# A change to a kernel

A Trainium2 kernel in raw Bass. Each change is traced through the code before it is run; then its result is given, and at the end why.

## The inputs

From the reference program:

~~~python
D_MODEL = 1024
BATCH = 1
SEQ = 512
DEPTH = 1
D_CONV = 1024
CONV_WIDTH = 31
RWKV_HEAD = 64
RWKV_HEADS = D_MODEL // RWKV_HEAD
D_RWKV = RWKV_HEADS * RWKV_HEAD
DECAY_LORA = 64
AAA_LORA = 64
TS_WIDTH = 3 * D_RWKV + DECAY_LORA + AAA_LORA
SPLITS = (D_CONV, 2 * D_CONV, 3 * D_CONV, 3 * D_CONV + TS_WIDTH, 3 * D_CONV + TS_WIDTH + D_RWKV, 3 * D_CONV + TS_WIDTH + D_RWKV + D_MODEL)
D_IN = 3 * D_CONV + TS_WIDTH + D_RWKV + 2 * D_MODEL
RWKV_SPLITS = (D_RWKV, 2 * D_RWKV, 3 * D_RWKV, 3 * D_RWKV + DECAY_LORA)
RMS_EPS = 1e-6
LN_EPS = 1e-5
GN_EPS = 64e-5
L2_EPS = 1e-12
DEPTH_2 = 2
CHUNK = 64
N_META = 16
Q_BLOCK = 128
N_A = max(1, DEPTH_2 // 2)
N_B = DEPTH_2 - N_A
N_HEADS = 8
A_HEAD_DIM = D_MODEL // N_HEADS
A_KV_HEADS = 2
IDX_HEADS = 8
IDX_DIM = 64
TOPK_MAX = 256
A_Q = N_HEADS * A_HEAD_DIM
A_KV = A_KV_HEADS * A_HEAD_DIM
A_IDXQ = IDX_HEADS * IDX_DIM
A_IN = A_Q + 2 * A_KV + A_IDXQ + IDX_DIM + IDX_HEADS
B_HEAD_DIM = D_MODEL // (2 * N_HEADS)
def setup_inputs(seed=0):
    out = dict(first_inputs(seed))
    for name, value in second_inputs(seed + 1).items():
        if name != "x":
            out[name + "_2"] = value
    return out
def setup_inputs(seed=0):
    import zlib
    import numpy as np
    out = dict(_drawn_inputs(seed))
    spreads = {}
    factors = {'ada_b': 3.27,
     'conv_b': 7.898,
     'conv_ln_b': 8.0,
     'rwkv_w2': 7.831,
     'rwkv_a0': 3.773,
     'rwkv_gn_b': 7.48,
     'qn_a_2': 5.697,
     'kn_a_2': 5.196,
     'lam_q1_2': 4.857,
     'lam_k1_2': 4.694,
     'lam_q2_2': 6.633,
     'conv_b_2': 4.414,
     'kn_b_2': 3.287,
     'qn_b_2': 3.739,
     'subln_b_2': 2.695}
    for name, (base, spread) in spreads.items():
        noise = np.random.default_rng([zlib.crc32(name.encode()), seed]).standard_normal(out[name].shape)
        drawn = base * np.exp(spread * noise) if base else spread * noise
        out[name] = __import__('jax').numpy.asarray(drawn.astype(out[name].dtype))
    for name, factor in factors.items():
        out[name] = (out[name] * factor).astype(out[name].dtype)
    return out
~~~

## The kernel

This version passes the check below. Parts that the changes do not touch are left out, as marked.

~~~python
from contextlib import ExitStack
from itertools import chain
import math
import numpy as np
import concourse.bass as bass
from concourse import mybir
F32 = mybir.dt.float32
F32R = mybir.dt.float32r
ALU = mybir.AluOpType
ACT = mybir.ActivationFunctionType
P = 128
S = 512
T = 528
HT = 264
# ... lines 15 to 18 left out
LOW = -3.0e38
LAM_INIT = 0.8 - 0.6 * math.exp(-0.3)
NRAW, NSPL = 5, 3
ON_POOL = ("w_in", "a_in", "out", "a_out", "b_out", "conv_out")
BEFORE = "pffftpfffftpfffffpfffffpftffffff"
# ... lines 24 to 29 stand in the diff
    for name, n in [("c", 8), ("ada_b", 24), ("norm_g", 8), ("conv_k", 31 * 8), ("conv_b", 8),
# ... lines 31 to 41 left out
CI, CONE, CBLK, CPAIR, CLEV = 0, 128, 256, 384, 512
CEYE2 = CLEV + 6 * 64
CSCAN = CEYE2 + 64
CEPS = CSCAN + 512
NC = CEPS + 8
EPS = (1e-6, 1e-5, 64e-5)
# ... lines 48 to 55 left out
def plan_units():
    units = []
# ... lines 58 to 86 left out
    for j in range(8):
# ... lines 88 to 99 stand in the diff
        for j in range(8):
            for k0, nk in ((0, 8), (8, 8), (16, 6)):
                units.append((f"down{layer}", j * P, k0, nk))
    return units
SIGNALS = {
# ... lines 105 to 130 left out
    "dve_out": "y mm conv_add conv_sum mean conv_centred conv_sq conv_normed conv_gated y2 gated mixed m x2",
# ... lines 132 to 138 stand in the diff
    "lo_pool": "lo_pool",
# ... lines 140 to 156 left out
    def at(self, step, *key):
        assert not self.known or (step, *key) in self.value, (step, key)
        return self.sems[SIGNAL_OF[step]], self.value.get((step, *key), 1)
class Waits:
    def __init__(self, engine):
        self.engine, self.seen = engine, {}
    def wait_ge(self, sem, value):
        if self.seen.get(id(sem), 0) < value:
            self.seen[id(sem)] = value
            self.engine.wait_ge(sem, value)
# ... lines 167 to 169 left out
def build(nc, wall, xT, vecs, consts, onehot, relt, lora, metaT, outT, gdram, odram):
    ctx = ExitStack()
    with ctx:
        tally = Tally(lambda name: ctx.enter_context(nc.semaphore("s_" + name)))
        up, at = tally.up, tally.at
# ... lines 175 to 179 left out
        def grid(t, k):
            return t.rearrange("p (k n) -> p k n", k=k)
        PS = ctx.enter_context(nc.psum_tensor("PS", [P, 8, 512], F32))
# ... lines 183 to 196 left out
        con = keep("con", NC)
# ... lines 198 to 201 left out
        def col(name, j=0):
            return vec[:, VEC[name] + j:VEC[name] + j + 1]
        def cst(first, n=128, parts=P):
            return con[0:parts, first:first + n]
        epscol = {x: con[:, CEPS + n:CEPS + n + 1] for n, x in enumerate(EPS)}
        ident, ones, blk = cst(CI), cst(CONE), cst(CBLK)
# ... lines 208 to 214 left out
        sq0 = grid(sb("sq", z1 + 16384, 2 * S), 2)
        acc0 = sb("acc", z1 + 20480, S)
# ... lines 217 to 240 left out
        AM, PQ = parts(tmp("AM", 1024)), parts(tmp("PQ", 1024))
# ... lines 242 to 256 left out
        rowsof = [slice(0, 64), slice(64, 128)]
# ... lines 258 to 275 left out
        HOFF = room - base - 8 * T * 4
        H = grid(sb("H", HOFF, 8 * T), 8)
# ... lines 278 to 283 left out
        NOFF = HOFF - 2 * 8 * T * 4
        m = [top]
        def blockmem(name, cols, dt=F32, parts=P):
            t = sb(name, m[0], cols, dt, parts)
            m[0] += (cols * 4 + 31) // 32 * 32
            assert m[0] <= NOFF, name
            return t
        nhi, nlo = grid(sb("nhi", NOFF, 8 * T, F32R), 8), grid(sb("nlo", NOFF + 8 * T * 4, 8 * T, F32R), 8)
        sq = grid(blockmem("sq3", 2 * T), 2)
        acc, rstd = blockmem("acc3", 536), blockmem("rstd3", 536)
# ... lines 294 to 305 left out
        vT = blockmem("vT", T)
        Vk = grid(blockmem("Vk", 5 * 256), 5)
# ... lines 308 to 311 left out
        PTa = [grid(blockmem("PT", 5 * P), 5)]
        stt_a = blockmem("stt", 64)
# ... lines 314 to 320 stand in the diff
        for layer in range(2):
# ... lines 322 to 327 left out
        olo_b = grid(sb("olo_b", m[0], 8 * T, F32R), 8)
        kB = grid(blockmem("kB", 8 * T), 8)
        Vb = grid(blockmem("Vb", 5 * 1024), 5)
        ohi_b = grid(sb("ohi_b", m[0], 8 * T, F32R), 8)
        qB = grid(blockmem("qB", 8 * T), 8)
        Lb = grid(blockmem("Lb", 6 * T), 6)
# ... lines 334 to 339 stand in the diff
            if n <= 512:
                return [(PS[:, b, 0:n], 0, n)]
            return [(PS[:, b, 0:HT], 0, HT), (PS[:, b + 1, 0:HT], HT, HT)]
        def psv(n, b):
            return PS[:, b, 0:n] if n <= 512 else PS[:, b:b + 2, 0:HT]
        def sv(ap, n):
            return ap if n <= 512 else ap.rearrange("p (a n) -> p a n", a=2)
        def rows_of(i):
            return (0, 16, 16) if i == 4 else (16 + P * i, P, WIDTH[i])
        def tz(h, i):
            return TZ[0:16, h, 400:416] if i == 4 else TZ[:, h, T - WIDTH[i]:T]
        units = plan_units()
        NU = len(units)
        offs, slot, LO = [], [], []
        n = s = 0
        for what, _, _, nk in units:
# ... lines 356 to 363 left out
        banks = {}
# ... lines 365 to 370 left out
        class Count:
            def __init__(self):
                self.next, self.done = 0, 0
            def take(self):
                while units[self.next][0] == "ada":
                    self.next += 1
                self.next += 1
                return self.next - 1
            def ahead(self, upto):
                was, self.done = self.done, max(self.done, min(upto, NU))
                return range(was, self.done)
        def run(order, **parts):
            for name in order:
                next(parts[name], None)
# ... lines 385 to 390 stand in the diff
        def turned_by(name, n):
            return (("b_PT_act" if name == "b" and n % 2 == 0 else name + "_PT"), n)
        def attention_steps():
            return [(h, i) for h in range(8) for i in (3, 2, 1, 0, 4)]
        def tensor(e):
            on = Waits(e)
            count = Count()
            def product(what, hi_, lo_, outs, rhs=None, start=True, stop=True, k0=0, order=None):
                i = count.take()
                assert units[i][0] == what, (i, units[i], what)
                nk, cuts = units[i][3], (whi[slot[i]], wlo[slot[i]])
                on.wait_ge(*at("hi", i))
                for k in range(nk):
                    if k:
# ... lines 405 to 411 stand in the diff
                        for n, (out, lo, w) in enumerate(outs):
                            q = e.matmul(out, cuts[a][:, k * P:(k + 1) * P], (hi_, lo_)[b][:, kr, lo:lo + w],
                                         start=start and k == 0 and a == b == 0, stop=stop and k == nk - 1 and a == 1)
                    if k == nk - 1:
                        q.then_inc(*up("unit", i))
# ... lines 417 to 501 left out
                def turn(name, src, *then):
                    b = bank((name, j), *then)
                    for t in range(4):
                        q = e.transpose(PS[:, b, t * P:(t + 1) * P], src(t), ident)
                    q.then_inc(*up("turned", name, j))
# ... lines 507 to 682 left out
            def bank_free(b, *then):
                for step in free2[b]:
                    on.wait_ge(*at(*step))
                free2[b] = then
            later = []
            def flush():
                while later:
                    later.pop(0)()
            def sums(src, n, b, mat):
                for out, lo, w in halves(n, b):
                    q = e.matmul(out, mat, src[:, lo:lo + w], start=True, stop=True)
                return q
# ... lines 695 to 733 left out
            def select():
                on.wait_ge(*at("ki"))
                for i in range(4):
# ... lines 737 to 746 left out
                        yield
# ... lines 748 to 757 stand in the diff
                normed("a_in", ("ka_raw", k), beside=sel)
                head_norm("ka", k, ones)
            for k in range(2):
# ... lines 761 to 767 stand in the diff
            for _ in sel:
                pass
            def attention(name, maps, qk, values, head, PT, Ls):
                flush()
                steps = attention_steps()
# ... lines 773 to 836 left out
            def qk_a(h, s, n):
                if n % 5 == 0:
# ... lines 839 to 851 stand in the diff
                for j in range(22):
                    for n in range(2):
                        normed(f"up{layer}", ("U", layer, j, n), (lambda k: on.wait_ge(*at(rhs, k))) if j == n == 0 else None)
                residual(f"down{layer}", f"ffn{layer}", fhi[layer], flo[layer], f"f{layer}", 3, last=layer == 1)
            residual("a_out", "res_a", ohi_a, olo_a, "oa")
            ffn(0, "res_a_n")
# ... lines 858 to 896 stand in the diff
        def scalar(e):
            on = Waits(e)
            count = Count()
# ... lines 900 to 904 left out
            def act(out, src, func, **kw):
                if func in (ACT.Ln, ACT.Exp):
                    log_exp()
                elif func in (ACT.Sigmoid, ACT.Silu, ACT.Tanh):
                    table[0] = func
                return e.activation(out, src, func, **kw)
# ... lines 911 to 919 left out
            def passed():
                ahead(count.take() + 3)
# ... lines 922 to 925 left out
            def power(dst, n, b, scale, eps, log, rsqrt):
                log_exp()
                act(sv(dst[:, 0:n], n), psv(n, b), ACT.Ln, scale=scale, bias=epscol[eps]).then_inc(*up(*log))
                on.wait_ge(*at(*log))
                act(dst[:, 0:n], dst[:, 0:n], ACT.Exp, scale=-0.5).then_inc(*up(*rsqrt))
# ... lines 931 to 1135 left out
            def flush():
                while later:
                    later.pop(0)()
            def normed(beside=None):
                if beside:
                    for _ in range(7):
                        next(beside, None)
                passed()
                flush()
# ... lines 1145 to 1171 left out
            act(kiT[64:128, :], kiT[0:64, :], ACT.Copy).then_inc(*up("ki"))
# ... lines 1173 to 1175 left out
            act(wtok[:, :, :], grid(PS[:, 4, 0:32], 4), ACT.Copy).then_inc(*up("wtok"))
            def select():
                for i in range(4):
                    q0, nq, w = rows_of(i)
                    for h in range(8):
# ... lines 1181 to 1183 left out
                        act(sv(rel[:, h % 2, 0:w], w), psv(w, (4, 6)[h % 2]), ACT.Relu, scale=0.125).then_inc(*up("rel", i, h))
                        yield
# ... lines 1186 to 1201 stand in the diff
            a_last = count.next - 1
            for _ in sel:
                pass
            def attention(name, maps, head, PT, Ls, st_, dst, dst_free):
                flush()
                steps = attention_steps()
                ring = 3 if maps == 2 else 2
                parts = []
                def cells(n, s):
                    c0 = 8 * (n % 3) + 4 * s
                    nq = rows_of(steps[n][1])[1]
                    return [st_[0:nq, c0 + k:c0 + k + 1] for k in range(3)]
# ... lines 1214 to 1268 left out
            attention("a", 1, head_a, PTa, La, stt_a, oTa, lambda h: on.wait_ge(*at("oa", h)))
            def residual(what, name, gname, gj, n_units, last=False):
                for j in range(8):
# ... lines 1272 to 1276 left out
                    if j == 0:
                        on.wait_ge(*at("unit", what))
                    act(nhi[:, j, :], H[:, j, :], ACT.Copy, scale=col(gname, gj + j)).then_inc(*up(name + "_hi", j))
                    if j >= 2:
                        on.wait_ge(*at(name + "_squares", j - 2))
# ... lines 1282 to 1288 stand in the diff
                        w0 = VEC["conv_w_2"] + layer * 132 + n * 22 + j
# ... lines 1290 to 1293 left out
                        act(V2[n], U0[layer][n][:, 0:T], ACT.Identity, scale=vec[:, w0:w0 + 1],
                            bias=vec[:, bc:bc + 1]).then_inc(*up("tap0", layer, j, n))
                    on.wait_ge(*at("taps", layer, j, 0))
                    act(V2[0], V2[0], ACT.Silu).then_inc(*up("f_silu", layer, j))
# ... lines 1298 to 1343 stand in the diff
            assert count.next == NU
        def vector(e):
            on = Waits(e)
            count = Count()
# ... lines 1348 to 1371 left out
            def passed():
                ahead(count.take() + 3)
                return count.next - 1
# ... lines 1375 to 1669 left out
            def operand_lo(k, gcol, name):
                e.scalar_tensor_tensor(nlo[:, k, :], H[:, k, :], gcol, nhi[:, k, :].bitcast(F32), ALU.mult,
                                       ALU.subtract).then_inc(*up(name, k))
# ... lines 1673 to 1689 left out
            def flush():
                while later:
                    later.pop(0)()
            turn2 = [0]
            def a_pair():
                turn2[0] += 1
                return 2 * ((turn2[0] - 1) % 2)
# ... lines 1697 to 1704 left out
            def evac(dst, b, i, *name):
                on.wait_ge(*at("unit", i))
                e.tensor_tensor(sv(dst, T), psv(T, b), sv(rstd[:, 0:T], T), ALU.mult).then_inc(*up(*name))
# ... lines 1708 to 1805 left out
                def cells(n, s):
                    c0 = 8 * (n % 3) + 4 * s
                    nq = rows_of(steps[n][1])[1]
                    return [st_[0:nq, c0 + k:c0 + k + 1] for k in range(3)]
# ... lines 1810 to 1868 left out
            def bias_a(n, h, i):
                if i == 4:
                    return tz(h, i)
                on.wait_ge(*at("bias", n))
                return MB[n % 2][:, 0:WIDTH[i]]
            def head_a(h, n):
                yield
                on.wait_ge(*at("oa_hi", h))
# ... lines 1877 to 1883 stand in the diff
                    operand_lo(j, col(gname, gj + j), name + "_n")
                    on.wait_ge(*at(name + "_sq", j))
                    accumulate(j, sq[:, j % 2, :], acc[:, 0:T], name + "_squares")
                for j in range(8):
# ... lines 1888 to 1891 left out
                        rest(j - 1)
# ... lines 1893 to 1902 stand in the diff
# ... lines 1903 to 1909 left out
                        e.scalar_tensor_tensor(V2[n], U0[layer][n][:, 1:1 + T], vec[:, w0 + 44:w0 + 45], V2[n], ALU.mult,
                                               ALU.add).then_inc(*up("tap1", layer, j, n))
                        on.wait_ge(*at("tap1", layer, j, n))
                        e.scalar_tensor_tensor(V2[n], U0[layer][n][:, 2:2 + T], vec[:, w0 + 88:w0 + 89], V2[n], ALU.mult,
                                               ALU.add).then_inc(*up("taps", layer, j, n))
# ... lines 1915 to 1917 left out
# ... lines 1918 to 1973 stand in the diff
        def gpsimd(e):
            on = Waits(e)
            count = Count()
            def ahead(upto):
                for i in count.ahead(upto):
                    if units[i][0] != "ada" and LO[i] == "lo_pool":
                        w = slice(0, units[i][3] * P)
                        on.wait_ge(*at("hi", i))
                        e.tensor_tensor(wlo[slot[i]][:, w], raw[i % NRAW][:, w], whi[slot[i]][:, w].bitcast(F32),
                                        ALU.subtract).then_inc(*up("lo_pool", i))
            def passed():
                ahead(count.take() + 3)
# ... lines 1986 to 2082 left out
            def normed(beside=None):
                if beside:
                    for _ in range(7):
                        next(beside, None)
                passed()
                next(scaling, None)
# ... lines 2089 to 2101 left out
                e.tensor_tensor(MB[n % 2][:, 0:w], tz(h, i), mask[i][:, :], ALU.add).then_inc(*up("bias", n))
# ... lines 2103 to 2197 left out
    for what, c0, k0, nk in plan_units():
# ... lines 2199 to 2212 left out
    lam = np.zeros((P, 4), np.float32)
# ... lines 2214 to 2235 left out
~~~

## The check

Each version is built for the chip and then run in the instruction-level simulator with its race detector on. The run must end, and the outputs must be finite and agree with the reference within bounds. A version can fail by a data race, a semaphore race, a deadlock, NaN or inf, wrong values, a read of memory that it has not written, or a refusal by the build. The simulator fills memory that was never written with NaN and refuses most reads of bytes that still belong to an earlier tile.

## Change 1, to the kernel above

~~~diff
--- before.py
+++ after.py
@@ -24,6 +24,8 @@
 PERIOD = ("c" "sc" "sc" "sc" "sc" "s" "fftftftftftff" "cscpsc" "t" "cpsc" "cpsc" "tt" "csc" "tt" "cccps" "ffffftfff"
           "c" "fpffftftftff" "cc" "ftftftftffff")
 SLOT = 1024
+BESIDE = "agagagagg" "agagagag" "agagagag" "aagaag" "aaaag"
+AFTER = "ag" * 10
 VEC = {}
 def _columns():
     at = 0
@@ -88,12 +90,14 @@
         units.append(("a_out", j * P, 0, 8))
     for layer in range(2):
         if layer:
-            for j in range(16):
-                units.append(("b_kv", j * P, 0, 8))
             for j in (0, 4, 1, 5, 2, 6, 3, 7):
                 units.append(("b_q", j * P, 0, 8))
-            for j in range(8):
-                units.append(("b_out", j * P, 0, 8))
+            for p in range(4):
+                for j in (p, 4 + p, 8 + 2 * p, 9 + 2 * p):
+                    units.append(("b_kv", j * P, 0, 8))
+            for k0 in (0, 4):
+                for j in range(8):
+                    units.append(("b_out", j * P, k0, 4))
         for j in range(22):
             units.append((f"up{layer}", j * P, 0, 8))
             units.append((f"up{layer}", 2816 + j * P, 0, 8))
@@ -132,7 +136,7 @@
     "dve_norm": "n0 x3_squares stats_0 stats_1 stats_meta",
     "dve_a": "ki_raw wi qi score ka_raw round above equal ranks picked ka va qa_raw qa",
     "dve_a_maps": "a_max a_neg a_inv a_PT a_PT_end oa",
-    "dve_rows": "res_a res_a_n res_a_squares ffn0 ffn0_n ffn0_squares res_b res_b_n res_b_squares ffn1 n2",
+    "dve_rows": "res_a res_a_n res_a_squares ffn0 ffn0_n ffn0_squares res_b1 res_b res_b_n res_b_squares ffn1 n2",
     "dve_ffn": "U_zero U tap1 taps f_gated f0 f1",
     "dve_b": "lam_pr lam_diff lam kb_raw kb vb qb_raw qb",
     "dve_b_maps": "b_max b_neg b_inv b_lam b_weights b_PT b_PT_end ob_f ob",
@@ -314,7 +318,7 @@
         ohi_a = grid(sb("ohi_a", m[0], 8 * T, F32R), 8)
         qall = grid(blockmem("qall", 8 * T), 8)
         PTa.append(grid(blockmem("PT2", 5 * P), 5))
-        sqh, oTa = acc, sq
+        sqh, oTa, vTb = acc, sq, sq
         gq, gsub = small[:, 56:58], small[:, 58:59]
         onecol = con[:, CONE:CONE + 1]
         fhi, flo, U0 = [], [], []
@@ -334,6 +338,7 @@
         PTb = [grid(blockmem("PTb", 5 * P), 5)]
         oTb = grid(blockmem("oT", 3 * T), 3)
         PTb.append(grid(blockmem("PTb2", 5 * P), 5))
+        sqb = blockmem("sqb", 536)
         stt_b, lam = small[:, 16:48], small[:, 48:56]
         place = [0, 4, 1, 5, 2, 6, 3, 7]
         def halves(n, b):
@@ -385,6 +390,12 @@
             for name in "cspft":
                 for _ in parts[name]:
                     pass
+        def run_beside(attend, made):
+            for name in "g" * 32 + 8 * BESIDE + AFTER:
+                next(attend if name == "a" else made, None)
+            for part in (attend, made):
+                for _ in part:
+                    pass
         shifts = [unit for j in range(-2, 9) for unit in fills(j) if unit[0] in ("low", "mix")]
         def nothing():
             return iter(())
@@ -405,7 +416,7 @@
                         yield
                     if rhs:
                         rhs(k0 + k)
-                    kr = order[k] if order else k0 + k
+                    kr = order[k0 + k] if order else k0 + k
                     for a, b in ((0, 0), (0, 1), (1, 0)):
                         if a and not k:
                             on.wait_ge(*at(LO[i], i))
@@ -748,10 +759,10 @@
                     for _ in range((3 if w == 144 else 16) + 2):
                         yield
             sel = select()
-            def turn_v(src, t_free):
+            def turn_v(src, b):
                 for c in range(5):
                     n = P if c < 4 else 16
-                    bb, c0 = (4, c * P) if c < 4 else (5, 0)
+                    bb, c0 = (b, c * P) if c < 4 else (b + 1, 0)
                     q = e.transpose(PS[0:n, bb, c0:c0 + P], src[:, c * P:c * P + n], ident)
                 return q
             for k in range(2):
@@ -761,7 +772,7 @@
                 normed("a_in", ("va", k), beside=sel)
                 on.wait_ge(*at("va", k))
                 bank_free(4, ("Vk", k))
-                turn_v(vT, None).then_inc(*up("va_turned", k))
+                turn_v(vT, 4).then_inc(*up("va_turned", k))
             for h in range(8):
                 normed("a_in", ("qa_raw", h), beside=sel)
                 head_norm("qa", h, ones)
@@ -839,13 +850,13 @@
                     on.wait_ge(*at("qa", h))
                 return slice(0, P), qall[:, h, :], kT[:, h // 4, :]
             attention("a", 1, qk_a, lambda h, c, m_: Vk[0:m_, c, (h // 4) * P:(h // 4 + 1) * P], lambda h: nothing(), PTa, La)
-            def residual(what, name, hi_, lo_, rhs, n_units=1, order=None, last=False):
+            def residual(what, name, hi_, lo_, rhs, n_units=1, order=None, last=False, first=0):
                 for j in range(8):
                     b = pair_of_banks((name, j))
                     for c in range(n_units):
                         full(what, hi_, lo_, [(PS[:, b, 0:S], 16, S)] if last else halves(T, b),
                              (lambda k: on.wait_ge(*at(rhs, k))) if j == 0 else None,
-                             start=(c == 0), stop=(c == n_units - 1), k0=8 * c, order=order)
+                             start=(c == 0), stop=(c == n_units - 1), k0=first + 8 * c, order=order)
                 if not last:
                     norm_end(name)
             def ffn(layer, rhs):
@@ -858,39 +869,108 @@
             on.wait_ge(*at("lam_pr"))
             bank_free(4, ("lam_exp",))
             e.matmul(PS[:, 4, 0:2], con[0:64, CONE:CONE + 128], lam[0:64, 0:2], start=True, stop=True).then_inc(*up("lam_sum"))
-            for k in range(8):
-                normed("b_kv", ("kb_raw", k), (lambda k: on.wait_ge(*at("ffn0_n", k))) if k == 0 else None)
-                head_norm("kb", k, blk)
-            for k in range(8):
-                normed("b_kv", ("vb", k))
-                def turn_vb(k=k):
-                    on.wait_ge(*at("vb", k))
-                    bank_free(4, ("Vb", k))
-                    turn_v(qB[:, 6 + k % 2, :], None).then_inc(*up("vb_turned", k))
-                later.append(turn_vb)
             for h in (0, 2, 4, 6):
                 for kt in (h // 2, 4 + h // 2):
-                    normed("b_q", ("qb_raw", kt), (lambda k: on.wait_ge(*at("n2", k))) if (h, kt) == (0, 0) else None)
+                    normed("b_q", ("qb_raw", kt), (lambda k: on.wait_ge(*at("ffn0_n", k))) if (h, kt) == (0, 0) else None)
                     head_norm("qb", kt, blk)
-            def qk_b(h, s, n):
-                kt = 4 * s + h // 2
-                if n % 5 == 0:
-                    on.wait_ge(*at("qb", kt))
-                return rowsof[h % 2], qB[:, kt, :], kB[:, kt, :]
-            def head_b(h):
-                yield
-                on.wait_ge(*at("ob_sq", h))
-                for k in range(2):
-                    for step in free2[2 * k]:
+            def made_beside():
+                def steps_of(what, b, hi_, lo_, rhs=None, order=None):
+                    for k, _ in enumerate(product(what, hi_, lo_, halves(T, b), rhs, order=order)):
+                        if k == 3 or (k == 1 and what == "b_out"):
+                            flush()
+                        yield
+                for p in range(4):
+                    for k in (p, 4 + p):
+                        b = banks["kb", k] = pair_of_banks(("kb_log", k))
+                        yield from steps_of("b_kv", b, nhi, nlo, (lambda k: on.wait_ge(*at("n2", k))) if k == 0 else None)
+                        def norm_k(k=k, b=b):
+                            on.wait_ge(*at("kb_sq", k))
+                            sums(sqh, T, b, blk).then_inc(*up("kb_sum", k))
+                        later.append(norm_k)
+                        yield
+                    for k in (2 * p, 2 * p + 1):
+                        b = banks["vb", k] = pair_of_banks(("Vb", k))
+                        yield from steps_of("b_kv", b, nhi, nlo)
+                        def turn_vb(k=k, b=b):
+                            on.wait_ge(*at("vb", k))
+                            turn_v(vTb[:, k % 2, :], b).then_inc(*up("vb_turned", k))
+                        later.append(turn_vb)
+                        yield
+                for j in range(8):
+                    b = pair_of_banks(("res_b1", j))
+                    yield from steps_of("b_out", b, ohi_b, olo_b, (lambda k: on.wait_ge(*at("ob", k))) if j == 0 else None, place)
+                    yield
+            def attend():
+                steps = attention_steps()
+                N = len(steps)
+                free_s, free_t, free_o = {4: free2[4], 5: free2[4]}, [free2[6]], [free2[6]]
+                def scores_free(bb, *then):
+                    for b in bb:
+                        for step in free_s[b]:
+                            on.wait_ge(*at(*step))
+                        free_s[b] = then
+                def scores(n, s):
+                    h, i = steps[n]
+                    q0, nq, w = rows_of(i)
+                    rows, kt = rowsof[h % 2], 4 * s + h // 2
+                    if n % 5 == 0:
+                        on.wait_ge(*at("qb", kt))
+                        on.wait_ge(*at("kb", kt))
+                    scores_free((4, 5) if w > 512 else (4 + s,), ("b_max", n, s))
+                    for out, lo, m_ in halves(w, 4 if w > 512 else 4 + s):
+                        q = e.matmul(out[0:nq, :], qB[rows, kt, q0:q0 + nq], kB[rows, kt, lo:lo + m_], start=True, stop=True)
+                    q.then_inc(*up("b_scores", n, s))
+                def turn(n):
+                    h, i = steps[n]
+                    q0, nq, w = rows_of(i)
+                    L = Lb[:, 2 * (n % 3), :]
+                    whole, rem = w // P, w % P
+                    on.wait_ge(*at("b_weights", n))
+                    if whole:
+                        for step in free_t[0]:
+                            on.wait_ge(*at(*step))
+                        free_t[0] = [turned_by("b", n)]
+                        for c in range(whole):
+                            q = e.transpose(PS[:, 6, c * P:c * P + nq], L[0:nq, c * P:(c + 1) * P], con[0:nq, CI:CI + nq])
+                        q.then_inc(*up("b_turned", n, 0))
+                    for step in free_o[0]:
                         on.wait_ge(*at(*step))
-                    q = e.matmul(PS[:, 1 + 2 * k, 0:HT], ones, sqh[:, k * HT:(k + 1) * HT], start=True, stop=True)
-                q.then_inc(*up("ob_sum", h))
-                yield
-                for k in range(2):
-                    free2[2 * k] = [*free2[2 * k], ("ob_log", h)]
-                yield
-            attention("b", 2, qk_b, lambda h, c, m_: Vb[0:m_, c, h * P:(h + 1) * P], head_b, PTb, Lb)
-            residual("b_out", "res_b", ohi_b, olo_b, "ob", order=place)
+                    e.transpose(PS[0:rem, 7, 256:256 + nq], L[0:nq, whole * P:w],
+                                con[0:nq, CI:CI + nq]).then_inc(*up("b_turned", n, 1))
+                def apply(n):
+                    h, i = steps[n]
+                    q0, nq, w = rows_of(i)
+                    pt, nt = PTb[n % 2], (w + P - 1) // P
+                    on.wait_ge(*at("Vb", h))
+                    on.wait_ge(*at("b_PT_end", n))
+                    if w >= P:
+                        on.wait_ge(*at(*turned_by("b", n)))
+                    for c in range(nt):
+                        m_ = min(P, w - c * P)
+                        q = e.matmul(PS[:, 7, 0:nq], Vb[0:m_, c, h * P:(h + 1) * P], pt[0:m_, c, 0:nq], start=(c == 0), stop=(c == nt - 1))
+                    q.then_inc(*up("b_applied", n))
+                    free_o[0] = [("b_o", n)]
+                for n in range(N + 6):
+                    if n < N:
+                        scores(n, 0)
+                    yield
+                    if n < N:
+                        scores(n, 1)
+                    yield
+                    if 2 <= n <= N + 1:
+                        turn(n - 2)
+                    yield
+                    if 3 <= n <= N + 2:
+                        apply(n - 3)
+                    if n >= 8 and n % 5 == 3:
+                        h = n // 5 - 1
+                        on.wait_ge(*at("ob_sq", h))
+                        scores_free((4, 5), ("ob_log", h))
+                        sums(sqb, T, 4, ones).then_inc(*up("ob_sum", h))
+                    yield
+                free2[4], free2[6] = [*free_s[4], *free_s[5]], [*free_t[0], *free_o[0]]
+            run_beside(attend(), made_beside())
+            residual("b_out", "res_b", ohi_b, olo_b, "ob", order=place, first=4)
             ffn(1, "res_b_n")
             flush()
             assert count.next == NU
@@ -1186,16 +1266,16 @@
                     for _ in range((3 if w == 144 else 16) + 2):
                         yield
             sel = select()
-            def turned_v(dst, k):
-                act(dst[:, 0:4, k * P:(k + 1) * P], grid(PS[:, 4, :], 4), ACT.Copy)
-                return act(dst[0:16, 4, k * P:(k + 1) * P], PS[0:16, 5, 0:P], ACT.Copy)
+            def turned_v(dst, k, b):
+                act(dst[:, 0:4, k * P:(k + 1) * P], grid(PS[:, b, :], 4), ACT.Copy)
+                return act(dst[0:16, 4, k * P:(k + 1) * P], PS[0:16, b + 1, 0:P], ACT.Copy)
             for k in range(2):
                 normed(sel)
                 head_norm("ka", k, kT[:, k, :], 4, 1.0 / 128, ("ka", k - 1) if k else None)
             for k in range(2):
                 normed(sel)
                 on.wait_ge(*at("va_turned", k))
-                turned_v(Vk, k).then_inc(*up("Vk", k))
+                turned_v(Vk, k, 4).then_inc(*up("Vk", k))
             for h in range(8):
                 normed(sel)
                 head_norm("qa", h, qall[:, h, :], 4, 1.0 / 128, ("qa", h - 1) if h else ("ka", 1))
@@ -1282,7 +1362,7 @@
                     act(sq[:, j % 2, :], H[:, j, :], ACT.Square).then_inc(*up(name + "_sq", j))
                 if not last:
                     norm_end(name)
-            def ffn(layer, gname=None):
+            def ffn(layer, gname=None, gj=0):
                 for j in range(22):
                     for n in range(2):
                         normed()
@@ -1298,46 +1378,114 @@
                     on.wait_ge(*at("f_gated", layer, j))
                     act(fhi[layer][:, j, :], V2[1], ACT.Copy).then_inc(*up("f_hi", layer, j))
                 up_last = count.next - 1
-                residual(up_last, f"ffn{layer}", gname, 0, 3, last=gname is None)
+                residual(up_last, f"ffn{layer}", gname, gj, 3, last=gname is None)
             residual(a_last, "res_a", "ln_ffn_g_2", 0, 1)
-            ffn(0, "kv_norm_g_2")
+            ffn(0, "ln_attn_g_2", 8)
             on.wait_ge(*at("lam_sum"))
             act(lam[:, 2:4], PS[:, 4, 0:2], ACT.Exp).then_inc(*up("lam_exp"))
-            for k in range(8):
-                normed()
-                head_norm("kb", k, kB[:, k, :], 4, 1.0 / 64, ("kb", k - 1) if k else None)
-            for k in range(8):
-                normed()
-                def turn_vb(k=k):
-                    on.wait_ge(*at("vb_turned", k))
-                    turned_v(Vb, k).then_inc(*up("Vb", k))
-                later.append(turn_vb)
-            on.wait_ge(*at("unit", count.next - 1))
-            for k in range(8):
-                act(nhi[:, k, :], H[:, k, :], ACT.Copy, scale=col("ln_attn_g_2", 8 + k)).then_inc(*up("n2_hi", k))
-            was = ("kb", 7)
+            was = None
             for h in (0, 2, 4, 6):
                 for kt in (h // 2, 4 + h // 2):
                     normed()
                     head_norm("qb", kt, qB[:, kt, :], 4, 1.0 / 64, was)
                     was = ("qb", kt)
-            b_last = count.next - 1
-            def head_b(h, n):
-                on.wait_ge(*at("b_o", n))
-                on.wait_ge(*(at("ob_f", h - 1) if h else at(*was)))
-                act(sqh[:, 0:T], oTb[:, h % 3, :], ACT.Square).then_inc(*up("ob_sq", h))
-                yield
-                yield
-                on.wait_ge(*at("ob_sum", h))
-                act(sv(sqh[:, 0:T], T), PS[:, 1:4:2, 0:HT], ACT.Ln, scale=1.0 / 128, bias=epscol[1e-6]).then_inc(*up("ob_log", h))
-                on.wait_ge(*at("ob_log", h))
-                act(sqh[:, 0:T], sqh[:, 0:T], ACT.Exp, scale=-0.5).then_inc(*up("ob_rs", h))
-                yield
-                if h % 2:
-                    for h2 in (h - 1, h):
-                        on.wait_ge(*at("ob_f", h))
-                        act(ohi_b[:, place[h2], :], oTb[:, h2 % 3, :], ACT.Copy).then_inc(*up("ob_hi", h2))
-            attention("b", 2, head_b, PTb, Lb, stt_b, oTb, lambda h: on.wait_ge(*at("ob", h)))
+            on.wait_ge(*at("unit", count.next - 1))
+            for k in range(8):
+                act(nhi[:, k, :], H[:, k, :], ACT.Copy, scale=col("kv_norm_g_2", k)).then_inc(*up("n2_hi", k))
+            def made_beside():
+                prior = [was]
+                def steps_of(nk, at_step):
+                    for k in range(nk - 1):
+                        if k == at_step:
+                            flush()
+                        yield
+                    passed()
+                for p in range(4):
+                    for k in (p, 4 + p):
+                        yield from steps_of(8, 3)
+                        on.wait_ge(*at("kb_raw", k))
+                        on.wait_ge(*at(*prior[0]))
+                        act(sqh[:, 0:T], kB[:, k, :], ACT.Square).then_inc(*up("kb_sq", k))
+                        prior[0] = ("kb", k)
+                        def norm_k(k=k):
+                            on.wait_ge(*at("kb_sum", k))
+                            power(sqh, T, banks["kb", k], 1.0 / 64, 1e-6, ("kb_log", k), ("kb_rs", k))
+                        later.append(norm_k)
+                        yield
+                    for k in (2 * p, 2 * p + 1):
+                        yield from steps_of(8, 3)
+                        def turn_vb(k=k):
+                            on.wait_ge(*at("vb_turned", k))
+                            turned_v(Vb, k, banks["vb", k]).then_inc(*up("Vb", k))
+                        later.append(turn_vb)
+                        yield
+                for j in range(8):
+                    yield from steps_of(4, 1)
+                    yield
+            def attend():
+                steps = attention_steps()
+                N = len(steps)
+                def cell(n, s, k):
+                    nq, c = rows_of(steps[n][1])[1], 8 * (n % 3) + 4 * s + k
+                    return stt_b[0:nq, c:c + 1]
+                def scores(n):
+                    h, i = steps[n]
+                    q0, nq, w = rows_of(i)
+                    on.wait_ge(*at("b_neg", n))
+                    for s in range(2):
+                        L = Lb[0:nq, 2 * (n % 3) + s, 0:w]
+                        act(L, L, ACT.Exp, bias=cell(n, s, 1), accum_out=cell(n, s, 2)).then_inc(*up("b_exp", n, s))
+                def weights(n):
+                    h, i = steps[n]
+                    q0, nq, w = rows_of(i)
+                    L = Lb[0:nq, 2 * (n % 3), 0:w]
+                    on.wait_ge(*at("b_inv", n))
+                    act(L, L, ACT.Copy, scale=cell(n, 0, 2)).then_inc(*up("b_scaled", n))
+                def turn(n):
+                    h, i = steps[n]
+                    q0, nq, w = rows_of(i)
+                    whole = w // P
+                    if whole and turned_by("b", n)[0] == "b_PT_act":
+                        on.wait_ge(*at("b_turned", n, 0))
+                        if n >= 2:
+                            on.wait_ge(*at("b_applied", n - 2))
+                        act(PTb[n % 2][:, 0:whole, :], PS[:, 6, 0:whole * P].rearrange("p (t n) -> p t n", n=P),
+                            ACT.Copy).then_inc(*up("b_PT_act", n))
+                def apply(n):
+                    h, i = steps[n]
+                    q0, nq, w = rows_of(i)
+                    on.wait_ge(*at("b_applied", n))
+                    if n % 5 == 0 and h > 2:
+                        on.wait_ge(*at("ob", h - 3))
+                    act(oTb[:, h % 3, q0:q0 + nq], PS[:, 7, 0:nq], ACT.Copy).then_inc(*up("b_o", n))
+                    if n % 5 == 4:
+                        on.wait_ge(*at("b_o", n))
+                        if h:
+                            on.wait_ge(*at("ob_f", h - 1))
+                        act(sqb[:, 0:T], oTb[:, h % 3, :], ACT.Square).then_inc(*up("ob_sq", h))
+                for n in range(N + 6):
+                    yield
+                    if n < N:
+                        scores(n)
+                    yield
+                    if 1 <= n <= N:
+                        weights(n - 1)
+                    if 2 <= n <= N + 1:
+                        turn(n - 2)
+                    yield
+                    if 3 <= n <= N + 2:
+                        apply(n - 3)
+                    if n >= 8 and n % 5 == 3:
+                        h = n // 5 - 1
+                        on.wait_ge(*at("ob_sum", h))
+                        power(sqb, T, 4, 1.0 / 128, 1e-6, ("ob_log", h), ("ob_rs", h))
+                    if n >= 15 and n % 10 == 5:
+                        for h in (n // 5 - 3, n // 5 - 2):
+                            on.wait_ge(*at("ob_f", h))
+                            act(ohi_b[:, place[h], :], oTb[:, h % 3, :], ACT.Copy).then_inc(*up("ob_hi", h))
+                    yield
+            run_beside(attend(), made_beside())
+            b_last = max(i for i in range(NU) if units[i][0] == "b_kv")
             residual(b_last, "res_b", "ln_ffn_g_2", 8, 1)
             ffn(1)
             flush()
@@ -1877,7 +2025,7 @@
                 e.tensor_tensor(olo_a[:, h, :], oTa[:, h % 2, :], ohi_a[:, h, :].bitcast(F32),
                                 ALU.subtract).then_inc(*up("oa", h))
             attention("a", 1, bias_a, lambda n, nq, L, sms: None, head_a, PTa, La, stt_a)
-            def residual(name, gname, gj, n_units, last=False):
+            def residual(name, gname, gj, n_units, last=False, after=None):
                 n, c0 = (S, 16) if last else (T, 0)
                 def rest(j):
                     on.wait_ge(*at(name + "_hi", j))
@@ -1893,10 +2041,12 @@
                     on.wait_ge(*at("unit", i))
                     if j == 0 and name == "res_a":
                         on.wait_ge(*at("H_scaled", 7))
+                    if after:
+                        on.wait_ge(*at(after, j))
                     e.tensor_tensor(sv(H[:, j, c0:], n), psv(n, b), sv(H[:, j, c0:], n), ALU.add).then_inc(*up(name, j))
                 if not last:
                     rest(7)
-            def ffn(layer, gname=None):
+            def ffn(layer, gname=None, gj=0):
                 for j in range(22):
                     for n in range(2):
                         b, i = normed()
@@ -1918,56 +2068,130 @@
                     on.wait_ge(*at("f_hi", layer, j))
                     e.tensor_tensor(flo[layer][:, j, :], V2[1], fhi[layer][:, j, :].bitcast(F32),
                                     ALU.subtract).then_inc(*up(f"f{layer}", j))
-                residual(f"ffn{layer}", gname, 0, 3, last=gname is None)
+                residual(f"ffn{layer}", gname, gj, 3, last=gname is None)
             residual("res_a", "ln_ffn_g_2", 0, 1)
-            ffn(0, "kv_norm_g_2")
+            ffn(0, "ln_attn_g_2", 8)
             pr, vl = lam[0:64, 0:2], VEC["lam"]
             e.tensor_tensor(pr, vec[0:64, vl:vl + 2], vec[0:64, vl + 2:vl + 4], ALU.mult).then_inc(*up("lam_pr"))
             on.wait_ge(*at("lam_exp"))
             e.tensor_tensor(lam[:, 4:5], lam[:, 3:4], lam[:, 2:3], ALU.subtract).then_inc(*up("lam_diff"))
             on.wait_ge(*at("lam_diff"))
             e.tensor_scalar(lam[:, 4:5], lam[:, 4:5], -LAM_INIT, None, ALU.add).then_inc(*up("lam"))
-            for k in range(8):
-                b, i = normed()
-                if k == 0:
-                    on.wait_ge(*at("ffn0_rstd"))
-                head_norm("kb", k, kB[:, k, :], col("kn_b_2"), b, i)
-            for k in range(8):
-                b, i = normed()
-                if k > 1:
-                    on.wait_ge(*at("Vb", k - 2))
-                evac(qB[:, 6 + k % 2, :], b, i, "vb", k)
-            for k in range(8):
-                on.wait_ge(*at("n2_hi", k))
-                operand_lo(k, col("ln_attn_g_2", 8 + k), "n2")
             for h in (0, 2, 4, 6):
                 for kt in (h // 2, 4 + h // 2):
                     b, i = normed()
-                    if kt == 3:
-                        on.wait_ge(*at("Vb", 7))
+                    if kt == 0:
+                        on.wait_ge(*at("ffn0_rstd"))
                     head_norm("qb", kt, qB[:, kt, :], gq[:, 1:2], b, i)
-            def combine_b(n, nq, L, sms):
-                on.wait_ge(*at("b_inv", n, 1))
-                e.tensor_tensor(sms[1], sms[1], lam[0:nq, 4:5], ALU.mult).then_inc(*up("b_lam", n))
-                on.wait_ge(*at("b_lam", n))
-                on.wait_ge(*at("b_scaled", n))
-                e.scalar_tensor_tensor(L[0], L[1], sms[1], L[0], ALU.mult, ALU.add).then_inc(*up("b_weights", n))
-            def head_b(h, n):
-                ot = oTb[:, h % 3, :]
-                yield
-                yield
-                on.wait_ge(*at("ob_rs", h))
-                e.scalar_tensor_tensor(ot, ot, gsub, sqh[:, 0:T], ALU.mult, ALU.mult).then_inc(*up("ob_f", h))
-                yield
-                if h % 2:
-                    for h2 in (h - 1, h):
-                        on.wait_ge(*at("ob_hi", h2))
-                        e.tensor_tensor(olo_b[:, place[h2], :], oTb[:, h2 % 3, :], ohi_b[:, place[h2], :].bitcast(F32),
-                                        ALU.subtract).then_inc(*up("ob", h2))
+            for k in range(8):
+                on.wait_ge(*at("n2_hi", k))
+                operand_lo(k, col("kv_norm_g_2", k), "n2")
+            def made_beside():
+                def steps_of(nk, at_step):
+                    for k in range(nk - 1):
+                        if k == at_step:
+                            flush()
+                        yield
+                for p in range(4):
+                    for k in (p, 4 + p):
+                        b = a_pair()
+                        yield from steps_of(8, 3)
+                        i = count.take()
+                        evac(kB[:, k, :], b, i, "kb_raw", k)
+                        def norm_k(k=k):
+                            on.wait_ge(*at("kb_rs", k))
+                            e.scalar_tensor_tensor(kB[:, k, :], kB[:, k, :], col("kn_b_2"), sqh[:, 0:T], ALU.mult,
+                                                   ALU.mult).then_inc(*up("kb", k))
+                        later.append(norm_k)
+                        ahead(i + 3)
+                        yield
+                    for k in (2 * p, 2 * p + 1):
+                        b = a_pair()
+                        yield from steps_of(8, 3)
+                        i = count.take()
+                        if k > 1:
+                            on.wait_ge(*at("vb_turned", k - 2))
+                        evac(vTb[:, k % 2, :], b, i, "vb", k)
+                        ahead(i + 3)
+                        yield
+                for j in range(8):
+                    b = a_pair()
+                    yield from steps_of(4, 1)
+                    i = count.take()
+                    on.wait_ge(*at("unit", i))
+                    e.tensor_tensor(sv(H[:, j, :], T), psv(T, b), sv(H[:, j, :], T), ALU.add).then_inc(*up("res_b1", j))
+                    ahead(i + 3)
+                    yield
+            def attend():
+                steps = attention_steps()
+                N = len(steps)
+                def cells(n, k):
+                    nq = rows_of(steps[n][1])[1]
+                    return stt_b[0:nq, 8 * (n % 3):8 * (n % 3) + 8].rearrange("p (s k) -> p s k", s=2)[:, :, k]
+                def scores(n, s):
+                    h, i = steps[n]
+                    q0, nq, w = rows_of(i)
+                    L = Lb[0:nq, 2 * (n % 3) + s, 0:w]
+                    pv = PS[0:nq, 4 + s, 0:w] if w <= 512 else PS[0:nq, 4:6, 0:HT]
+                    on.wait_ge(*at("b_scores", n, s))
+                    if s == 0 and n >= 3:
+                        on.wait_ge(*at("b_turned", n - 3, 1))
+                    e.tensor_tensor_reduce(sv(L, w), pv, sv(tz(h, i), w), 1.0, LOW, ALU.add, ALU.max,
+                                           cells(n, 0)[:, s:s + 1]).then_inc(*up("b_max", n, s))
+                    if s:
+                        on.wait_ge(*at("b_max", n, 1))
+                        e.tensor_scalar(cells(n, 1), cells(n, 0), -1.0, None, ALU.mult).then_inc(*up("b_neg", n))
+                def weights(n):
+                    h, i = steps[n]
+                    q0, nq, w = rows_of(i)
+                    L, sums = [Lb[0:nq, 2 * (n % 3) + s, 0:w] for s in range(2)], cells(n, 2)
+                    on.wait_ge(*at("b_exp", n, 1))
+                    e.reciprocal(sums, sums).then_inc(*up("b_inv", n))
+                    on.wait_ge(*at("b_inv", n))
+                    e.tensor_tensor(sums[:, 1:2], sums[:, 1:2], lam[0:nq, 4:5], ALU.mult).then_inc(*up("b_lam", n))
+                    on.wait_ge(*at("b_lam", n))
+                    on.wait_ge(*at("b_scaled", n))
+                    e.scalar_tensor_tensor(L[0], L[1], sums[:, 1:2], L[0], ALU.mult, ALU.add).then_inc(*up("b_weights", n))
+                def turn(n):
+                    h, i = steps[n]
+                    q0, nq, w = rows_of(i)
+                    whole, rem = w // P, w % P
+                    pt = PTb[n % 2]
+                    if n >= 2:
+                        on.wait_ge(*at("b_applied", n - 2))
+                    if whole and turned_by("b", n)[0] != "b_PT_act":
+                        on.wait_ge(*at("b_turned", n, 0))
+                        e.tensor_copy(pt[:, 0:whole, :],
+                                      PS[:, 6, 0:whole * P].rearrange("p (t n) -> p t n", n=P)).then_inc(*up("b_PT", n))
+                    on.wait_ge(*at("b_turned", n, 1))
+                    e.tensor_copy(pt[0:rem, whole, 0:nq], PS[0:rem, 7, 256:256 + nq]).then_inc(*up("b_PT_end", n))
+                for n in range(N + 6):
+                    if n < N:
+                        scores(n, 0)
+                    yield
+                    if n < N:
+                        scores(n, 1)
+                    yield
+                    if 1 <= n <= N:
+                        weights(n - 1)
+                    if 2 <= n <= N + 1:
+                        turn(n - 2)
+                    yield
+                    if n >= 9 and n % 5 == 4:
+                        h = n // 5 - 1
+                        on.wait_ge(*at("ob_rs", h))
+                        e.scalar_tensor_tensor(oTb[:, h % 3, :], oTb[:, h % 3, :], gsub, sqb[:, 0:T], ALU.mult,
+                                               ALU.mult).then_inc(*up("ob_f", h))
+                    if n >= 15 and n % 10 == 5:
+                        for h in (n // 5 - 3, n // 5 - 2):
+                            on.wait_ge(*at("ob_hi", h))
+                            e.tensor_tensor(olo_b[:, place[h], :], oTb[:, h % 3, :], ohi_b[:, place[h], :].bitcast(F32),
+                                            ALU.subtract).then_inc(*up("ob", h))
+                    yield
             on.wait_ge(s_tz, 32)
             on.wait_ge(*at("TZ", 1))
-            attention("b", 2, lambda n, h, i: tz(h, i), combine_b, head_b, PTb, Lb, stt_b)
-            residual("res_b", "ln_ffn_g_2", 8, 1)
+            run_beside(attend(), made_beside())
+            residual("res_b", "ln_ffn_g_2", 8, 1, after="res_b1")
             ffn(1)
             flush()
             assert count.next == NU
~~~

### Trace

1. The diff, hunk by hunk.
 - `BESIDE`, `AFTER`: schedule strings.
 - `plan_units`: `b_q` moves ahead of `b_kv`; `b_kv` goes in four groups (p, 4+p, 8+2p, 9+2p); `b_out` splits into `k0` 0 and 4 with `nk` 4.
 - `SIGNALS`: `res_b1` on a vector semaphore.
 - `vTb = sq`; a new `sqb` of 536 columns.
 - `run_beside` interleaves two generators; `kr = order[k0 + k]`; `turn_v` takes its bank.
 - Tensor: `b_kv` and half of `b_out` in bank pairs 0/2, attention in banks 4 to 7.
 - Scalar and vector: matching generators; `gj` in `ffn`; the two norms swapped.
 - Vector `residual` gains `after`.

2. Schedule counts. `BESIDE` holds 20 `a` and 16 `g`, so the totals are 170 `a` and 32 + 128 + 10 = 170 `g`. Made: 16 units of 7 + 1 yields make 128, and 8 units of 3 + 1 make 32, so 160 in all. Attend: 46 trips of 4 yields make 184; the 14 left are drained. All three engines yield the same number of times per unit and per trip, and flush at index 3 (or 1 for `b_out`). The orders align.

3. Do K and V arrive before use? The first 32 `g` cover kb 0, kb 4, vb 0, vb 1. The vb 1 turn is flushed in the next unit, near `g` 36; `apply(5)` comes at trip 8. For head 2 (trip 10) `g` has reached 64: kb 1 and kb 5 were normalized by about `g` 52, and vb 3 is turned near `g` 68, before `apply(10)` at trip 13. Heads 4 and 6 repeat this with p = 2 and 3. `scores` and `apply` wait on `kb`, `qb` and `Vb`, and no wait points forward in the merged order.

4. Does `b_out` find its operand? Its first half reads `place[0..3]` = 0, 4, 1, 5 and waits for `ob` 0 to 3. `ob` 2 and 3 are issued at trip 25, while `b_out` starts at trip 30. The second half has `first=4`, giving `order[4..7]` = 2, 6, 3, 7 and waits on `ob` 4 to 7, issued by trip 45. Trip 45 exists, since `range(N + 6)` ends there. The sum into `H` is ordered by `res_b1` and `after`.

5. Aliases: `olo_b` starts where `kB` does, and `ohi_b` where `qB` does. At trip 15 scalar writes `ohi_b[:, 0]` after waiting on `ob_f` 0, though head 1 also reads `qB[:, 0]`. Could head 1 still be reading? Scalar waited on `ob_sum` 1 at trip 13, which follows head 1's score matmuls on the tensor engine. Vector, before `olo_b`, waited on `ob_rs` 1. Later K tiles go to slots 1, 5 and so on, not 0 and 4. Closed.

6. `vTb` on `sq`: vb 2 waits for `vb_turned` 0, and so on. `res_b` squares overwrite `sq` on scalar, which has already waited for `vb_turned` 7. `sqh` is protected by `prior`: kb 0 waits for the last `qb`, later ones for the previous `kb`. `nhi` is rewritten only after the last `b_q` unit, and before `res_b` after the last `b_kv` unit.

7. `sqb` and `oTb`: `ob_sq` h waits on `ob_f` h-1, issued at trip 9 for h = 0 against trip 12 for the next square. `oTb` slot reuse waits on `ob` h-3: `apply(15)` at trip 18 needs `ob` 0 from trip 15; `apply(35)` at trip 38 needs `ob` 4 from trip 35. The space for `sqb` is about 2.1 KiB, guarded by the `assert` in `blockmem`; the offsets are left out.

8. Banks 4, 5 and 6. A score of 528 columns takes both 4 and 5 and waits on `b_max` of both through `scores_free`. `ob_sum` takes the same pair and leaves `ob_log` as its release. Bank 6 waits on `turned_by` of the last whole transpose. These close by bank, including the alternation of ACT and DVE readers.

9. Bank 7 holds two things: the product at `PS[:, 7, 0:nq]` and the remainder transpose at `PS[0:rem, 7, 256:256 + nq]`. On trip n tensor issues `turn(n - 2)`, then `apply(n - 3)`. With n = 6: `turn(4)` waits on `b_weights` 4 and on `free_o` = `b_o` 2, then writes columns 256 on and increments `b_turned` (4, 1). Vector then reads them:
 `e.tensor_copy(pt[0:rem, whole, 0:nq], PS[0:rem, 7, 256:256 + nq])`, which increments `b_PT_end` 4.

10. What holds `apply(3)` back from bank 7 during that copy? Its waits are `Vb` h, `b_PT_end` n with n = 3, and `turned_by("b", 3)`. All concern step 3. None concerns `b_PT_end` 4. A `g` step between them, if any, waits on weights and pair releases, not on this copy. The matmul therefore writes columns 0 to 127 of bank 7, partitions 0 to 127, with no order against the vector read at columns 256 on, partitions 0 to 15. The bytes differ, but the bank and quadrant 0 are the same.

11. Is overlap reachable? Vector runs `weights(n - 1)` ahead of `turn(n - 2)` in the same slot, while tensor needs only the weights of n-2. The copy may lag while `apply` proceeds. The Trainium skill's PSUM page says a TensorE write and a VectorE read in one bank and quadrant raise an error even at disjoint columns, and that order must be kept by bank and quadrant.

12. Trips elsewhere: at n = 20, `turn(18)` and `apply(17)` stand the same way; at n = 41, `turn(39)` and `apply(38)` likewise. Scalar's `b_o` copy from bank 7 is also unordered against that vector copy, a pair of reads. The opposite direction is guarded: `turn` waits on `b_o` before touching the bank, although its columns differ from those of the copy.

13. Weighing. The schedule, aliases, operands and releases of the other banks close. The one open place is bank 7: `apply(n - 3)` writes while vector may still read the remainder of `turn(n - 2)`, from the first head on and in every head. No values need go wrong for it to be reported, so the forecast is a PSUM bank conflict. The doubt is whether the detector counts disjoint columns of one bank.

Verdict before the run: it fails with a data race (chance of passing: 37 in 100).

### Result

The version failed with a data race.

~~~text
PsumBankConflict: PSUM bank conflict (core 0): PE WRITE(PS) and the earlier DVE READ(PS) both use PSUM bank 7, partitions 0-31, and nothing orders them: the earlier instruction is DVE instruction #1609 and engine PE is only synchronized with DVE instructions through #1608.
Prior Instruction I-23197 : DVE TensorCopy wait:S[s_b_maps]>=8 out=[dt.float32@PTb_183_set+512:[[640, 16], [1, 128]]] in=[dt.float32@PS_set+3840:[[4096, 16], [1, 128]]]  update:S[s_dve_b_maps]++1
Current Instruction I-12776 :  PE Matmult out=[dt.float32@PS_set+3840:[[4096, 16], [1, 128]]] in=[dt.float32@con_61_set:[[1480, 128], [1, 128]], dt.float32@Lb_182_set+1440:[[3168, 128], [1, 16]]] start_tensor_calc=True stop_tensor_calc=True is_transpose=True tile_size=(128, 32) tile_position=(0, 0)  update:S[s_b_maps]++1
~~~

## Trying a fix

The message names another pair than step 10. PS offset 3840 is 7*512+256. The earlier DVE copy writes column 512 of its PT tile, so `whole` is 4; its wait for 8 fits `b_turned` (0, 1), so it is step 0. Lb offset 1440 is 2*528+384, the 16-column remainder of step 1. The change's `turn(n)` waits on `b_weights` n, which vector issues just before `turn(n - 1)`: #1608 against #1609. `free_o` holds the initial release, later `b_o` n-2. The remainder write therefore needs `b_PT_end` n-1. Step 10's product needs `b_PT_end` n+1, capped at N-1. A third slip: no `turn` precedes `apply(39)`, so nothing waits for `b_o` 38; `apply` must wait on `free_o` itself. Waits at the two writers keep the schedule.

~~~diff
--- before.py
+++ after.py
@@ -934,4 +934,6 @@
                             q = e.transpose(PS[:, 6, c * P:c * P + nq], L[0:nq, c * P:(c + 1) * P], con[0:nq, CI:CI + nq])
                         q.then_inc(*up("b_turned", n, 0))
+                    if n:
+                        on.wait_ge(*at("b_PT_end", n - 1))
                     for step in free_o[0]:
                         on.wait_ge(*at(*step))
@@ -943,5 +945,7 @@
                     pt, nt = PTb[n % 2], (w + P - 1) // P
                     on.wait_ge(*at("Vb", h))
-                    on.wait_ge(*at("b_PT_end", n))
+                    on.wait_ge(*at("b_PT_end", min(n + 1, N - 1)))
+                    for step in free_o[0]:
+                        on.wait_ge(*at(*step))
                     if w >= P:
                         on.wait_ge(*at(*turned_by("b", n)))
~~~

Bank 7 now passes in one order: remainder transpose, vector copy, product, scalar copy. That order also separates the two readers. No cycle arises: vector's `turn(n + 1)` needs only `b_applied` n-1 and transposes already issued, and scalar's `b_o` n-1 belongs to the previous trip. No memory or signal is added. The stop came at step 1, so races in later heads, the split `b_out` or left-out helpers may still appear. Chance of passing: 77 in 100.

The patched version passed the check.

The passing run confirms that the reported conflict is gone; the patched version was not run on a chip. The patch cures the fault. With the wait in `apply`, the one in `turn` is needed at n = 1 alone. The overlap of a product with the next remainder copy is given up. No run tested the `apply` waits alone. "needs only `b_applied` n-1" leaves out `b_exp` and `b_scaled` n+2, which vector's `weights` waits on first in that trip.

## Why change 1 failed

The deciding rule is the Trainium skill's, on its PSUM page: accesses by two engines are kept apart by bank × quadrant. Here even the columns coincide, so a transpose and its predecessor's reader need an order on any reading of the rule. Before the change these steps ran through the shared `attention("b", 2, ...)`, whose body is left out; that version passed. A run on a chip could go wrong: that page names `PSUM_COLLISION` and wrong reads, and the remainder can also be overwritten before it is copied.

The trace in hindsight. Bank 7 was right, the reported pair was not. Steps 9 to 11 decided it with `apply(n - 3)` against the copy of `turn(n - 2)`, while the run stopped on two neighbouring remainders.

Step 12, "The opposite direction is guarded: `turn` waits on `b_o`", holds for scalar's product copy but not for the remainder copy: `turn(n - 2)` waits on `b_o` n-4 at latest, which does not cover `b_PT_end` n-3. Step 9 had `turn(4)` waiting on `b_o` 2 and left the copy of step 3 untested. Step 12 also missed the last product: no `turn` comes between `apply(38)` and `apply(39)`, so nothing held that write back for scalar's copy `b_o` 38.

Step 13's doubt about disjoint columns stays open, since the reported pair shares its columns. The trace's own pair and the read pair of step 12 are real by the code; the patched version's waits in `apply` order both.

To carry over. When a software pipeline shares one PSUM bank and quadrant between a transpose and a product, check the next step's transpose against the previous step's evacuation as well as against the product: a wait on an earlier step's product copy covers the transpose's reader only if that product, or its copy, itself came after the reader.
